# A change to a kernel

A Trainium2 kernel in Tile. Each change is traced through the code before it is run; then its result is given, and at the end why.

## The inputs

From the reference program:

~~~python
D_MODEL = 1024
BATCH = 1
SEQ = 512
DEPTH = 1
CTX_LEN = 256
GRID_W = 64
CHUNK = 64
N_DIR = 2
GLA_HEADS = 4
GLA_DK = 64
GLA_DV = 128
GLA_RANK = 16
GLA_TAU = 16.0
GLA_QK = GLA_HEADS * GLA_DK
GLA_V = GLA_HEADS * GLA_DV
GDN_HEADS = 4
GDN_DK = 128
GDN_DV = 128
GDN_QK = GDN_HEADS * GDN_DK
GDN_V = GDN_HEADS * GDN_DV
CONV_K = 3
CONV_CH = 2 * GDN_QK + GDN_V
EPS = 1e-6
SPLIT_SIZES = (GLA_QK, GLA_QK, GLA_V, GLA_V, N_DIR * GLA_RANK,
               GDN_QK, GDN_QK, GDN_V, GDN_V, N_DIR * GDN_HEADS, N_DIR * GDN_HEADS,
               2 * D_MODEL)
D_IN = sum(SPLIT_SIZES)
DEPTH_2 = 2
HEAD_DIM = 64
NSA_HEADS = 4
NSA_KV_HEADS = 1
CMP_LEN = 32
CMP_STRIDE = 16
CMP_HIDDEN = 128
SEL_BLOCK = 64
SEL_TOP = 16
NSA_WINDOW = 512
MLA_HEADS = 4
MLA_Q_RANK = 256
MLA_KV_RANK = 128
MLA_NOPE = 64
MLA_ROPE = 32
MLA_V = 64
ROPE_THETA = 10000.0
SWA_HEADS = 8
SWA_KV_HEADS = 1
SWA_WINDOW = 128
REL_BUCKETS = 32
REL_MAX_DIST = 512
N_BIAS_HEADS = NSA_HEADS + SWA_HEADS
NEG = -1e30
def setup_inputs(seed=0):
    out = dict(first_inputs(seed))
    for name, value in second_inputs(seed + 1).items():
        if name != "x":
            out[name + "_2"] = value
    return out
def setup_inputs(seed=0):
    import zlib
    import numpy as np
    out = dict(_drawn_inputs(seed))
    spreads = {}
    factors = {'c_ctx': 2.693,
     'gla_ub': 5.999,
     'gla_onorm': 4.464,
     'gdn_onorm': 4.427,
     'b_gate': 4.251,
     'mla_q_norm_2': 3.016,
     'swa_sinks_2': 6.147}
    for name, (base, spread) in spreads.items():
        noise = np.random.default_rng([zlib.crc32(name.encode()), seed]).standard_normal(out[name].shape)
        drawn = base * np.exp(spread * noise) if base else spread * noise
        out[name] = __import__('jax').numpy.asarray(drawn.astype(out[name].dtype))
    for name, factor in factors.items():
        out[name] = (out[name] * factor).astype(out[name].dtype)
    return out
~~~

## The kernel

This version passes the check below. Parts that the changes do not touch are left out, as marked.

~~~python
import math
from contextlib import ExitStack
from itertools import zip_longest
import numpy as np
import concourse.bass as bass
import concourse.tile as tile
from concourse import mybir
F32 = mybir.dt.float32
F32R = mybir.dt.float32r
I32 = mybir.dt.int32
AF = mybir.ActivationFunctionType
ALU = mybir.AluOpType
AX = mybir.AxisListType
PSUM = bass.MemoryType.PSUM
DRAM = bass.MemoryType.DRAM
P = 128
D = 1024
KT = D // P
T = 512
TC = 256
TA = T + TC
NT = T // P
NTC = TC // P
EPS = 1e-6
NEG = -1e30
X0 = TC
def const_tables():
    c = {}
    s, t = np.arange(P)[:, None], np.arange(64)[None, :]
    m = s % 64
    c["mx_f"] = np.where(t < m, 0.0, -NEG)
    c["mx_b"] = np.where(t > m, 0.0, -NEG)
    c["mn_f"] = np.where(m <= t, 0.0, NEG)
    c["mn_b"] = np.where(m >= t, 0.0, NEG)
    t = np.arange(P)[None, :]
    c["blk2"] = m // 32 == np.arange(2)[None]
    return {k: np.ascontiguousarray(v, np.float32) for k, v in c.items()}
def const_tables_gla():
    c = {}
    s, t = np.arange(P)[:, None], np.arange(P)[None, :]
    c["diag2"] = 2.0 * np.eye(P)
    for m in (64, 32, 16, 8, 4, 2, 1):
        c[f"gl{m}"] = (s // (2 * m) == t // (2 * m)) & (s // m != t // m)
    return {k: np.ascontiguousarray(v, np.float32) for k, v in c.items()}
def const_tables_tri():
    c = {}
    s, t = np.arange(P)[:, None], np.arange(P)[None, :]
    same = s // 64 == t // 64
    c["tri_f"] = same & (s <= t)
    c["tri_b"] = same & (s >= t)
    c["tri_a"] = same
    return {k: np.ascontiguousarray(v, np.float32) for k, v in c.items()}
def t5_bucket(d):
    d = np.maximum(d, 0)
    large = 16 + (np.log(np.maximum(d, 1).astype(np.float32) / np.float32(16))
                  / np.float32(math.log(512 / 16)) * np.float32(16)).astype(np.int32)
    return np.where(d < 16, d, np.minimum(large, 31))
# ... lines 58 to 80 left out
def packed(tables):
    at, n = {}, 0
    for name, v in tables.items():
        at[name] = (n, v.shape[1])
        n += v.shape[1]
    return at, n
TABLES = (const_tables(), *const_tables_2(), const_tables_gla(), const_tables_tri())
BANKS = {
    "sb": "CC", "mm": "A", "sm": "EBBE", "cm0": "ACCC", "cm1": "CCC", "tr": "D", "f": "B", "b": "C", "o": "DD",
    "g": "EE", "st": "EBCCDE", "s": "B", "ot": "C", "oo": "DE", "nv": "AA", "nk": "DC", "nc": "BDACEE",
    "nq": "B", "ng": "AAACE", "lq": "A", "lk": "A", "gb": "AABBCCDE", "sq": "A", "mp": "BA", "gp": "A",
    "lx": "AE", "ly": "B", "gt": "BD", "fa": "A", "fb": "A", "fc": "A", "mt": "BBDD", "ga": "A", "sn": "BBE",
    "on": "C", "no": "D", "sc": "ED", "oc": "EAE", "sl": "B", "ol": "C", "lo": "AD", "ro": "ABBADEBB"
}
class K:
    def __init__(self, tc, ins, ctx):
        self.tc, self.nc, self.ins, self.ctx = tc, tc.nc, ins, ctx
        self.n = 0
        self.flip = 0
        self.split_on = "PVV"
        self.step = 256
        self.tables = {}
        self.turn = {}
    def pool(self, name, bufs=1, space=None, stack=None, side=None):
        kw = {} if space is None else {"space": space}
        if side:
            kw["side"] = side
        return (stack or self.ctx).enter_context(self.tc.tile_pool(name=name, bufs=bufs, **kw))
    def t(self, pool, shape, dt=F32, tag=None, bufs=None):
        self.n += 1
        kw = {} if bufs is None else {"bufs": bufs}
        return pool.tile(list(shape), dt, tag=tag or f"t{self.n}", name=f"{tag or 't'}_{self.n}", **kw)
    def one(self, stack, shape, dt=F32, side=None):
        self.n += 1
        return self.t(self.pool(f"p{self.n}", stack=stack, side=side), shape, dt)
    def ps(self, name="sm"):
        self.turn[name] = self.turn.get(name, -1) + 1
        tags = BANKS[name]
        tag = tags[self.turn[name] % len(tags)]
        return self.t(self.psum, [P, 512], F32, tag=tag, bufs=1 + (tag in "ABC"))
    def load_tables(self, which, stack=None, side=None, rows=P, t=None):
        at, n = packed(TABLES[which])
        if t is None:
            t = self.t(self.pool(f"tables{which}", stack=stack, side=side), [P, n], F32)
        self.nc.sync.dma_start(t[:rows], self.ins[f"const{which}"][:rows])
        self.tables.update({name: t[:, a:a + m] for name, (a, m) in at.items()})
    def const(self, name):
        return self.tables[name]
def mm(k, out, lhsT, rhs, start=True, stop=True, **kw):
    return k.nc.tensor.matmul(out, lhsT, rhs, start=start, stop=stop, **kw)
def tr(k, out, in_):
    return k.nc.tensor.transpose(out, in_, k.ident[:in_.shape[0], :in_.shape[0]])
def flat(ap):
    names = " ".join(f"d{i}" for i in range(len(ap.shape)))
    return ap.rearrange(f"{names} -> ({names})") if len(ap.shape) > 1 else ap
def bc(ap, shape):
    return ap.to_broadcast(shape)
def split(k, raw, hi, lo):
    k.nc.scalar.copy(hi, raw)
    k.flip += 1
    eng = k.nc.gpsimd if k.split_on[k.flip % len(k.split_on)] == "P" else k.nc.vector
    eng.tensor_tensor(lo, raw, hi.bitcast(F32), op=ALU.subtract)
# ... lines 143 to 146 left out
        self.tiles = []
        gaps, at0 = [], 0
        for at, n in sorted((at, n) for _, n, at in pieces) + [(width, 0)]:
            if at > at0:
                gaps.append((at0, at))
            at0 = at + n
        for k0 in range(0, kt, self.per):
            n = min(self.per, kt - k0)
            raw = k.t(k.wpool, [P, n, width], F32, tag="wraw", bufs=k.w_bufs)
            hi, lo = home[k0 // self.per] if home else [k.t(k.wpool, [P, n, width], F32R, tag=tag, bufs=k.w_bufs)
                                                        for tag in ("whi", "wlo")]
            for g0, g1 in gaps:
                k.nc.gpsimd.memset(raw[:, :, g0:g1], 0.0)
            for col, m, at in pieces:
                k.nc.sync.dma_start(raw[:, :, at:at + m], w[:, k0:k0 + n, col:col + m])
            split(k, raw, hi, lo)
            self.tiles.append((hi, lo))
    def __call__(self, kt, c0, n):
        return [x[:, kt % self.per, c0:c0 + n] for x in self.tiles[kt // self.per]]
def three(k, out, a, b, first, last):
    (ahi, alo), (bhi, blo) = a, b
    mm(k, out, ahi, bhi, start=first, stop=False)
    mm(k, out, ahi, blo, start=False, stop=False)
    mm(k, out, alo, bhi, start=False, stop=last)
def project(k, w, h, n=T, c0=0, tag="mm", step=None):
    ps = k.ps(tag)
    h = [x if isinstance(x, list) else [x[:, kt] for kt in range(x.shape[1])] for x in h]
    m = len(h[0])
    step = step or k.step
    for a in range(0, n, step):
        b = min(a + step, n)
        for kt in range(m):
            three(k, ps[:, a:b], w(kt, c0, P), [x[kt][:, a:b] for x in h], kt == 0, kt == m - 1)
    return ps[:, :n]
def by_tokens(k, w, h, tt, n, ps):
    for kt in range(KT):
        three(k, ps[:, :n], [x[:, kt, tt * P:tt * P + P] for x in h], w(kt, 0, n), kt == 0, kt == KT - 1)
    return ps[:, :n]
def power(k, out, x, scale, eps):
    nc = k.nc
    nc.vector.tensor_scalar(out, x, scale, eps, op0=ALU.mult, op1=ALU.add)
    nc.gpsimd.tensor_tensor(out, out, k.mhalf[:out.shape[0], :out.shape[1]], op=ALU.pow)
def rms_rows(k, pool, x, n, tag):
    nc = k.nc
    junk = k.t(pool, [P, n], F32, tag="junk", bufs=2)
    ss = k.t(pool, [P, 1], F32, tag=tag + "ss", bufs=4)
    nc.scalar.activation(junk, x, AF.Square, accum_out=ss)
    r = k.t(pool, [P, 1], F32, tag=tag + "r", bufs=4)
    power(k, r, ss, 1.0 / n, EPS)
    return r
def setup(k):
    nc = k.nc
    k.cpool = k.pool("consts")
    k.dram = k.pool("dram", space=DRAM)
    k.psum = k.pool("psum", space=PSUM)
    k.wpool = k.pool("w")
    k.w_bufs = 4
    k.ident = k.t(k.cpool, [P, P], F32)
    k.mhalf = k.t(k.cpool, [P, 32], F32)
    nc.vector.memset(k.mhalf, -0.5)
    k.ones = k.t(k.cpool, [P, P], F32)
    nc.vector.memset(k.ones, 1.0)
def load_vectors(k, stack):
    nc, ins, pool = k.nc, k.ins, k.cpool
    first = [("c", "c", 8), ("c_ctx", "c_ctx", 8)]
    rows = [("b_mod", "b_mod", 24), ("norm_g", "norm_g", 8),
            ("b_gate", "b_gate", 16), ("gla_ub", "gla_ub", 4),
            ("q_norm", "mla_q_norm_2", 4), ("kv_norm", "mla_kv_norm_2", 2),
            ("gla_onorm", "gla_onorm", 1), ("gdn_onorm", "gdn_onorm", 1)]
    k.vec = {}
    tmp = k.pool("vec", stack=stack, side="right")
    def columns(names, queue):
        total = sum(n for _, _, n in names)
        st = k.t(tmp, [P, P])
        out = k.t(pool, [P, total])
        a = 0
        for name, src, n in names:
            queue.dma_start(st[a:a + n], flat(ins[src]).rearrange("(b p) -> b p", p=P))
            k.vec[name] = out[:, a:a + n]
            a += n
        ps = k.ps("st")
        tr(k, ps[:, :total], st[:total])
        nc.vector.tensor_copy(out, ps[:, :total])
        return out
    nc.scalar.dma_start(k.ident, ins["ident"])
    k.vec["cc"] = columns(first, nc.scalar)
    yield
    k.conv = columns([("conv", "gdn_conv", 108)], nc.gpsimd).rearrange("p (a b) -> p a b", b=12)
    columns(rows, nc.gpsimd)
    k.bgate2 = k.t(pool, [P, 16])
    nc.vector.tensor_scalar(k.bgate2, k.vec["b_gate"], 0.5, None, op0=ALU.mult)
    yield
def modulate(k, hx, hc, lhs, tab, tri, room):
    nc, ins = k.nc, k.ins
    V, A, G = nc.vector, nc.scalar, nc.gpsimd
    room = [r.rearrange("p a b c -> p (a b c)")[:, i:i + D] for r in room for i in range(0, r[0].size(), D)]
    with ExitStack() as es:
        vectors = load_vectors(k, es)
        next(vectors)
        pre = k.pool("pre", stack=es, side="right")
        xres = k.t(pre, [P, NT, D], F32)
        cres = k.t(pre, [P, NTC, D], F32)
        for dst, src, n in ((cres, ins["ctx"][0], NTC), (xres, ins["x"][0], NT)):
            for a in range(0, n, 2):
                nc.scalar.dma_start(dst[:, a:a + 2], src[a * P:(a + 2) * P].rearrange("(t p) d -> p t d", p=P))
        xT = k.t(pre, [P, KT, T], F32)
        cT = k.t(pre, [P, KT, TC], F32)
        sc = k.t(pre, [P, 16], F32)
        A.activation(sc, k.vec["cc"], AF.Tanh, scale=0.5)
        V.scalar_tensor_tensor(sc, sc, 1.0, k.vec["cc"], op0=ALU.add, op1=ALU.mult)
        wide = k.t(pre, [P, KT, 32], F32)
        G.memset(wide, 0.0)
        V.tensor_scalar(wide[:, :, 0:2], sc.rearrange("p (v kt) -> p kt v", v=2), 0.5, None, op0=ALU.mult)
        G.tensor_copy(lhs, wide[:, :, 0:2])
        next(vectors)
        mod = [(k.ps("mm")) for _ in range(2)]
        for j in range(2):
            for kt in range(0, KT, 2):
                for u in range(2):
                    w = room[(8 * j + kt + u) % len(room)].rearrange("p (a n) -> p a n", a=2)
                    c = u * D + 512 * j
                    nc.sync.dma_start(w, ins["w_mod"][0, kt * P:(kt + 2) * P, c:c + 512].rearrange("(a p) n -> p a n", p=P))
                    for a in range(2):
                        mm(k, mod[j][32 * u:32 * u + 32], wide[:, kt + a], w[:, a], kt + a == 0, kt + a == KT - 1)
        k.load_tables(4, t=tri)
        k.load_tables(0, t=tab)
        for src, n, dst in ((cres, NTC, cT), (xres, NT, xT)):
            for tt in range(n):
                r = rms_rows(k, pre, src[:, tt], D, "x")
                V.tensor_scalar(src[:, tt], src[:, tt], r, None, op0=ALU.mult)
            for kt in range(KT):
                ps = k.ps("st")
                for tt in range(n):
                    tr(k, ps[:, tt * P:(tt + 1) * P], src[:, tt, kt * P:(kt + 1) * P])
                (V.tensor_copy if kt % 2 else A.copy)(dst[:, kt], ps[:, :n * P])
        for j in range(2):
            modsb = k.t(pre, [64, 512], F32)
            V.tensor_copy(modsb, mod[j][:64])
            ps = k.ps("st")
            for b in range(4):
                tr(k, ps[:, b * 64:(b + 1) * 64], modsb[:, b * P:(b + 1) * P])
            half = ps[:, :256].rearrange("p (b u r) -> p u b r", b=4, u=2)
            bmod = k.vec["b_mod"][:, :16].rearrange("p (u b) -> p u b", u=2)[:, :, 4 * j:4 * j + 4]
            cols = k.t(pre, [P, 2, 2, 4], F32)
            for v in range(2):
                V.tensor_tensor(cols[:, v], half[:, :, :, v], bmod, op=ALU.add)
                V.scalar_tensor_tensor(cols[:, v, 1], cols[:, v, 1], 1.0, k.vec["norm_g"][:, 4 * j:4 * j + 4],
                                       op0=ALU.add, op1=ALU.mult)
            for v, src, (hi, lo) in ((1, cT, hc), (0, xT, hx)):
                for b in range(4):
                    kt = 4 * j + b
                    shift, scale = (cols[:, v, u, b:b + 1] for u in range(2))
                    A.activation(hi[:, kt], src[:, kt], AF.Identity, scale=scale, bias=shift)
                    V.tensor_scalar(src[:, kt], src[:, kt], scale, shift, op0=ALU.mult, op1=ALU.add)
                    (G if v or b == 3 else V).tensor_tensor(lo[:, kt], src[:, kt], hi[:, kt].bitcast(F32), op=ALU.subtract)
def silu2(k, out, x, tmp=None):
    tmp = out if tmp is None else tmp
    k.nc.scalar.activation(tmp, x, AF.Tanh, scale=0.5)
    k.nc.vector.scalar_tensor_tensor(out, tmp, 1.0, x, op0=ALU.add, op1=ALU.mult)
def first_block(k, es):
    spill = {n: k.t(k.dram, [m, P, T], F32) for n, m in (("ma", 8), ("bg", 4), ("mb", 8))}
    spill["gt"] = k.t(k.dram, [2, 512], F32)
    win = k.ins["w_in"][0]
    em = ExitStack()
    with ExitStack() as e0:
        rq = k.t(k.cpool, [P, NT, 4], F32)
        op = k.pool("o", stack=e0, side="right")
        with ExitStack() as e1:
            hx = [k.one(e1, [P, KT, T], F32R) for _ in range(2)]
            big = k.pool("fb", stack=e1)
            tab = k.t(big, [P, packed(TABLES[0])[1]])
            s = {"kn": k.t(big, [P, 6, 4, P], F32), "v": k.t(big, [P, 6, 4, P], F32),
                 "kc": k.t(big, [P, 4, TC], F32), "kq": k.t(big, [P, 4, 8, P], F32), "rq": rq}
            oa = k.t(op, [P, NT, 4, P], F32, tag="o", bufs=1)
            with ExitStack() as e2:
                hc = [k.one(e2, [P, KT, TC], F32R) for _ in range(2)]
                tri = k.one(e2, [P, 3 * P])
                lhs = k.t(big, [P, KT, 2], F32)
                modulate(k, hx, hc, lhs, tab, tri, [s[n] for n in ("kn", "v", "kq")])
                with ExitStack() as e3:
                    bias_rows(k, e3)
                cp = k.pool("conv", stack=e2)
                with ExitStack() as e3:
                    k.load_tables(3, e3, side="right")
                    lp = k.pool("gla", stack=e3, side="right")
                    gates = small_block(k, big, lp, win, hx, hc)
                    gla(k, lp, win, hx, hc, gates, oa, 0)
                    convs(k, cp, win, hx, hc, 0, s)
                    gla(k, lp, win, hx, hc, gates, oa, 1)
                convs(k, cp, win, hx, hc, 1, s)
            gp = k.pool("gdnp", stack=e0, side="right")
            gc = k.pool("gdnc", stack=e1, side="right")
            fp = k.pool("fill", stack=e1)
            ya = [k.one(e1, [P, 4, T], F32R) for _ in range(2)]
            k.split_on = "VP"
            gla_out(k, fp, win, hx, oa, ya)
            ob = k.t(op, [P, NT, 4, P], F32, tag="o", bufs=1)
            Ls = [k.t(gp, [P, 4, 6, 64], F32, tag="L", bufs=2) for _ in range(2)]
            AT = [gdn_scores(k, gp, gates, pp, s, Ls) for pp in range(2)]
            TT = [gdn_inverses(k, gp, gc, gates, d, Ls[d]) for d in range(2)]
            gdn_chains(k, gp, gc, gates, s, TT, AT, ob)
            residual_gate(k, gp, fp, lhs, spill)
            gdn_gates(k, fp, win, hx, spill)
            yb = gdn_gated(k, gp, gc, ob, rq, spill)
            fillers(k, fp, win, hx, ya, spill)
        k.h = [k.one(es, [P, KT, T], F32R) for _ in range(2)]
        x = k.t(k.pool("x", stack=es), [P, NT, D], F32)
        k.lpool = k.pool("layer", stack=es)
        k.nc.sync.dma_start(x, k.ins["x"][0].rearrange("(t p) d -> p t d", p=P))
        k.split_on = "V"
        finish = merge(k, em, yb, spill, x)
    finish()
    k.split_on = "PV"
    em.close()
    return x
def residual_gate(k, early, pool, lhs, spill):
    nc = k.nc
    V = nc.vector
    acc = k.t(early, [P, 2, T], F32, tag="X", bufs=1)
    for kt in range(KT):
        for j in range(2):
            w = k.t(k.wpool, [P, 512], F32, tag="wraw", bufs=k.w_bufs)
            nc.sync.dma_start(w, k.ins["w_mod"][0, kt * P:(kt + 1) * P, 2 * D + 512 * j:2 * D + 512 * j + 512])
            c = lhs[:, kt, 0:1]
            if kt == 0:
                V.tensor_scalar(acc[:, j], w, c, None, op0=ALU.mult)
            else:
                V.scalar_tensor_tensor(acc[:, j], w, c, acc[:, j], op0=ALU.mult, op1=ALU.add)
    ps = k.ps("mm")
    y, bias = (k.t(pool, [P, T], F32, tag="fill", bufs=2) for _ in range(2))
    for j in range(2):
        one = slice(32 * j, 32 * j + 1)
        mm(k, ps[one], k.ones[:, 0:1], acc[:, j])
        nc.sync.dma_start(bias[one], k.ins["b_mod"][0:1, 2 * D + 512 * j:2 * D + 512 * j + 512])
        V.tensor_tensor(y[one], ps[one], bias[one], op=ALU.add)
        nc.sync.dma_start(spill["gt"][j:j + 1], y[one])
def gdn_gates(k, pool, win, hx, spill):
    nc = k.nc
    for b in range(4):
        y = k.t(pool, [P, T], F32, tag="fill", bufs=2)
        silu2(k, y, project(k, Weights(k, win, [(3104 + P * b, P, 0)]), hx, T, tag="fa"))
        nc.sync.dma_start(spill["bg"][b], y)
def fillers(k, pool, win, hx, ya, spill):
    nc = k.nc
    for b in range(16):
        y = k.t(pool, [P, T], F32, tag="fill", bufs=2)
        ps = project(k, Weights(k, win, [(3632 + P * b, P, 0)]), hx, T, tag="fb")
        nc.scalar.activation(y, ps, AF.Tanh, bias=k.bgate2[:, b:b + 1], scale=0.5)
        if b < 8:
            if b % 2 == 0:
                w = Weights(k, k.ins["w_gla_out"][0], [(P * b, 256, 0)], kt=4, width=256)
            ps = project(k, w, ya, T, b % 2 * P, tag="fc")
            nc.vector.scalar_tensor_tensor(y, y, 1.0, ps, op0=ALU.add, op1=ALU.mult)
            nc.sync.dma_start(spill["ma"][b], y)
        else:
            nc.sync.dma_start(spill["mb"][b - 8], y)
def rows_out(k, mT, src, home, done, after=None):
    w = Weights(k, src, [(0, 512, 0)], width=512)
    ps = [k.ps("ro") for _ in range(NT)]
    for tt in range(NT):
        by_tokens(k, w, mT, tt, 512, ps[tt])
    w = Weights(k, src, [(512, 512, 0)], width=512, home=[[x[:, None] for x in h] for h in home])
    for tt in range(NT):
        done(tt, 0, ps[tt])
    for tt in range(NT + 1):
        if tt < NT:
            ps = k.ps("ro")
            by_tokens(k, w, mT, tt, 512, ps)
        if tt and after:
            after(tt - 1)
        if tt < NT:
            done(tt, 512, ps)
def gdn_gated(k, pool, small, ob, rq, spill):
    nc = k.nc
    V, A, G = nc.vector, nc.scalar, nc.gpsimd
    out = {}
    for half in (1, 0):
        hi = k.t(pool, [P, 1536], F32R, tag="L", bufs=2)[:, :D].rearrange("p (h n) -> p h n", h=4)
        lo = k.t(pool, [P, 4, 256], F32R, tag=("lt", "X")[half], bufs=1)
        ys = k.t(pool, [P, 6, 256], F32, tag=("TT", "row")[half], bufs=2 - half)[:, :4]
        nc.sync.dma_start(ys, spill["bg"][:, :, 256 * half:256 * half + 256].rearrange("h p n -> p h n"))
        for i in (2, 3) if half else (1, 0):
            ss, r2 = (k.t(small, [P, 4], F32, tag=tag, bufs=2) for tag in ("oss", "or2"))
            V.tensor_tensor(r2, rq[:, i], rq[:, i], op=ALU.mult)
            for h in range(4):
                junk = k.t(small, [P, 256], F32, tag="Y", bufs=2)[:, :P]
                A.activation(junk, ob[:, i, h], AF.Square, accum_out=ss[:, h:h + 1])
            V.tensor_tensor(ss, ss, r2, op=ALU.mult)
            power(k, ss, ss, 1.0 / P, EPS)
            V.tensor_tensor(ss, ss, rq[:, i], op=ALU.mult)
            V.tensor_tensor(ob[:, i], ob[:, i], bc(ss[:, :, None], [P, 4, P]), op=ALU.mult)
        for pp in range(2):
            heads = slice(2 * pp, 2 * pp + 2)
            ps = k.ps("mt")
            for n in range(4):
                tr(k, ps[:, n * P:(n + 1) * P], ob[:, 2 * half + n % 2, 2 * pp + n // 2])
            y4, p4 = (x.rearrange("p (n u j) -> p n u j", u=2, j=64)
                      for x in (ys[:, heads].rearrange("p h n -> p (h n)"), ps))
            for u in range(2):
                V.scalar_tensor_tensor(y4[:, :, u], p4[:, :, 1 - u], k.vec["gdn_onorm"][:, 0:1], y4[:, :, u],
                                       op0=ALU.mult, op1=ALU.mult)
            split(k, ys[:, heads], hi[:, heads], lo[:, heads])
        out[half] = hi, lo
    return out
def merge(k, es, yb, spill, x):
    nc, ins = k.nc, k.ins
    V, A, G = nc.vector, nc.scalar, nc.gpsimd
    mT = k.h
    gt, fg = (k.one(es, [P, D]) for _ in range(2))
    pool = k.pool("merge", stack=es)
    nc.scalar.dma_start(gt, flat(spill["gt"]).partition_broadcast(P))
    nc.scalar.dma_start(fg, ins["final_g"].partition_broadcast(P))
    norm_pre = vector_row(k, "norm_pre_2", 0)
    for half in (1, 0):
        ns = slice(256 * half, 256 * half + 256)
        for b in range(0, KT, 2):
            w = Weights(k, ins["w_gdn_out"][0], [(P * b, 256, 0)], kt=4, width=256)
            g, m = (k.t(pool, [P, 2, 256], F32, tag=tag, bufs=4) for tag in "gm")
            nc.sync.dma_start(g, spill["mb"][b:b + 2, :, ns].rearrange("b p n -> p b n"))
            nc.sync.dma_start(m, spill["ma"][b:b + 2, :, ns].rearrange("b p n -> p b n"))
            ps = k.ps("mp").rearrange("p (b n) -> p b n", b=2)
            for u in range(2):
                for kt in range(4):
                    three(k, ps[:, u], w(kt, u * P, P), [y[:, kt] for y in yb[half]], kt == 0, kt == 3)
            V.scalar_tensor_tensor(g, g, 1.0, ps, op0=ALU.add, op1=ALU.mult)
            G.tensor_tensor(m, m, g, op=ALU.add)
            split(k, m, mT[0][:, b:b + 2, ns], mT[1][:, b:b + 2, ns])
    def finish():
        wr = k.pool("wr", stack=es, side="right")
        home = [[k.t(wr, [P, T], F32R) for _ in range(2)] for _ in range(KT)]
        sq = k.t(pool, [P, NT, 2], F32)
        def done(tt, c, ps):
            t = k.t(pool, [P, T], F32, tag="g", bufs=4)
            V.scalar_tensor_tensor(t, ps, 0.25, gt[:, c:c + T], op0=ALU.mult, op1=ALU.mult)
            xs = x[:, tt, c:c + T]
            (V if c else G).tensor_tensor(xs, xs, t, op=ALU.add)
            A.activation(t, xs, AF.Square, accum_out=sq[:, tt, c // T:c // T + 1])
            if c:
                r = k.t(pool, [P, 1], F32, tag="mr", bufs=4)
                V.tensor_reduce(r, sq[:, tt], op=ALU.add, axis=AX.X)
                power(k, r, r, 1.0 / D, EPS)
                V.scalar_tensor_tensor(x[:, tt], x[:, tt], r, fg, op0=ALU.mult, op1=ALU.mult)
        rows_out(k, mT, ins["w_o"][0], home, done, lambda tt: to_features(k, x, norm_pre, k.h, tt))
    return finish
def gla_out(k, pool, win, hx, oa, ya):
    nc = k.nc
    V, A, G = nc.vector, nc.scalar, nc.gpsimd
    junk = k.t(pool, [P, T], F32, tag="fill", bufs=2)[:, :P]
    ss = k.t(pool, [P, 16], F32)
    for i in range(16):
        A.activation(junk, oa[:, i // 4, i % 4], AF.Square, accum_out=ss[:, i:i + 1])
    power(k, ss, ss, 1.0 / P, EPS)
    for i in range(NT):
        V.tensor_tensor(oa[:, i], oa[:, i], bc(ss[:, 4 * i:4 * i + 4, None], [P, 4, P]), op=ALU.mult)
    for h in range(4):
        y = k.t(pool, [P, T], F32, tag="fill", bufs=2)
        silu2(k, y, project(k, Weights(k, win, [(1024 + P * h, P, 0)]), hx, T, tag="gp"))
        ps = k.ps("gt")
        for i in range(NT):
            tr(k, ps[:, i * P:(i + 1) * P], oa[:, i, h])
        V.scalar_tensor_tensor(y, ps, k.vec["gla_onorm"][:, 0:1], y, op0=ALU.mult, op1=ALU.mult)
        split(k, y, ya[0][:, h], ya[1][:, h])
def softplus_tail(k, u, e):
    nc = k.nc
    for a, b in zip(u, e):
        nc.vector.scalar_tensor_tensor(b, a, -1.0, a, op0=ALU.mult, op1=ALU.max)
    for b in e:
        nc.scalar.activation(b, b, AF.Exp, scale=-1.0)
    for b in e:
        nc.scalar.activation(b, b, AF.Ln, bias=1.0)
def small_block(k, pool, lpool, win, hx, hc):
    nc, ins = k.nc, k.ins
    V, A, G = nc.vector, nc.scalar, nc.gpsimd
    g = {}
    w = Weights(k, win, [(1536, 32, 0), (3616, 16, 32)])
    sm = k.t(lpool, [48, TA], F32)
    pc = project(k, w, hc, TC, tag="sb")
    A.copy(sm[:, :X0], pc[:48])
    px = project(k, w, hx, T, tag="sb", step=512)
    A.copy(sm[:, X0:], px[:48])
    g["alr"] = sm[:32]
    up = k.t(lpool, [32, 512], F32)
    G.memset(up, 0.0)
    for d in range(2):
        nc.scalar.dma_start(up[16 * d:16 * d + 16, 256 * d:256 * d + 256], ins["gla_up"][0, d])
    g["up"] = up
    dtb = k.t(pool, [P, 2, 8], F32)
    for r, name in enumerate(("gdn_dt_bias", "gdn_a_log")):
        nc.scalar.dma_start(dtb[:, r], flat(ins[name]).partition_broadcast(P))
    ps = k.ps()
    pv = ps[:, :6 * 48].rearrange("p (t c) -> p t c", c=48)
    for t in range(6):
        tr(k, pv[:, t], sm[:, t * P:(t + 1) * P])
    beta = k.t(pool, [P, 6, 8], F32)
    A.activation(beta, pv[:, :, 32:40], AF.Tanh, scale=0.5)
    V.tensor_scalar(beta, beta, 0.5, 0.5, op0=ALU.mult, op1=ALU.add)
    g["beta"] = beta
    u = k.t(pool, [P, 6, 8], F32)
    V.tensor_tensor(u, pv[:, :, 40:48], bc(dtb[:, 0:1], [P, 6, 8]), op=ALU.add)
    e = k.t(pool, [P, 6, 8], F32)
    softplus_tail(k, [u], [e])
    V.scalar_tensor_tensor(u, u, 0.0, e, op0=ALU.max, op1=ALU.add)
    A.activation(dtb[:, 1], dtb[:, 1], AF.Exp)
    V.scalar_tensor_tensor(u, u, -1.0, bc(dtb[:, 1:2], [P, 6, 8]), op0=ALU.mult, op1=ALU.mult)
    uf = u.rearrange("p a b -> p (a b)")
    ps = k.ps()
    tot = ps[:, 0:48].rearrange("p (a b) -> p a b", b=8)
    mm(k, ps[:, 0:48], k.const("tri_a"), uf)
    mm(k, ps[:, 48:96], k.const("tri_f"), uf)
    mm(k, ps[:, 96:144], k.const("tri_b"), uf)
    ps2 = k.ps()
    mm(k, ps[:, 144:192], k.ones[:64], uf[:64])
    mm(k, ps2[:, :48], k.ones[64:], uf[64:])
    gam = k.t(pool, [P, 6, 8], F32)
    for d in range(2):
        V.tensor_copy(gam[:, :, 4 * d:4 * d + 4],
                      ps[:, 48 + 48 * d:96 + 48 * d].rearrange("p (a b) -> p a b", b=8)[:, :, 4 * d:4 * d + 4])
    g["gam"] = gam
    ekl = k.t(pool, [P, 6, 8], F32)
    V.tensor_tensor(ekl, tot, gam, op=ALU.subtract)
    V.tensor_scalar(ekl, ekl, 0.0, None, op0=ALU.min)
    A.activation(ekl, ekl, AF.Exp)
    g["ekl"] = ekl
    neg = k.t(pool, [P, 6, 8], F32)
    A.activation(neg, gam, AF.Exp)
    swap = k.t(pool, [P, 6, 8], F32)
    for u in range(2):
        G.tensor_copy(swap[64 - 64 * u:128 - 64 * u], neg[64 * u:64 * u + 64])
    g["swap"] = swap
    V.tensor_scalar(neg, neg, -1.0, None, op0=ALU.mult)
    g["neg"] = neg
    egl = k.t(pool, [P, 2, 6, 8], F32)
    A.activation(egl[:, 0].rearrange("p a b -> p (a b)"), ps[:, 144:192], AF.Exp)
    A.activation(egl[:, 1].rearrange("p a b -> p (a b)"), ps2[:, :48], AF.Exp)
    g["egl"] = egl
    gT = k.t(lpool, [P, TA], F32, tag="a3", bufs=2)[:8]
    for a, n in ((0, 4), (4, 2)):
        ps = k.ps()
        for t in range(n):
            tr(k, ps[:8, t * P:(t + 1) * P], gam[:, a + t])
        V.tensor_copy(gT[:, a * P:(a + n) * P], ps[:8, :n * P])
    g["rows"] = k.t(k.dram, [2, 8, 6, 64], F32)
    for u in range(2):
        nc.sync.dma_start(g["rows"][u], gT.rearrange("p (t u j) -> p u t j", u=2, j=64)[:, u])
    return g
def gla(k, pool, win, hx, hc, g, oa, b):
    nc, ins = k.nc, k.ins
    V, A, G = nc.vector, nc.scalar, nc.gpsimd
# ... lines 595 to 614 left out
    A.copy(kT[:, :X0], project(k, w, hc, TC, tag="ga"))
    A.copy(kT[:, X0:], project(k, w, hx, T, tag="ga", step=512 if b == 0 else 256))
    w = Weights(k, win, [(P * b, P, 0)])
    qT = k.t(pool, [P, T], F32, tag="aqT", bufs=1)
    A.activation(qT, project(k, w, hx, T, tag="ga", step=512 if b == 0 else 256), AF.Copy, scale=0.125)
    v = k.t(pool, [P, 6, 2, P], F32, tag="av", bufs=1)
    w = Weights(k, win, [(512 + 256 * b, 256, 0)], width=256)
    for t in range(6):
        h, tt = (hc, t) if t < 2 else (hx, t - 2)
        A.copy(v[:, t].rearrange("p h e -> p (h e)"), by_tokens(k, w, h, tt, 256, k.ps("ga")[:, :256]))
    kh = []
# ... lines 626 to 636 left out
        tiles = (0, 1, 2, 3, 4) if d == 0 else (1, 0, 5, 4, 3)
# ... lines 638 to 650 left out
        ht, tiles = kh[d]
# ... lines 652 to 721 left out
def conv_block(k, pool, win, hx, hc, blk, y, out, bank):
    nc = k.nc
    V, A, G = nc.vector, nc.scalar, nc.gpsimd
    w = Weights(k, win, [(1568 + P * blk, P, 0)])
    if hc is not None:
# ... lines 727 to 730 left out
        A.copy(pad[:, 1:TC + 1], project(k, w, hc, TC, tag=bank))
        acc = y[:, :X0]
        for j in (1, 0, 2):
            s = k.conv[:, 3 + j, blk:blk + 1]
            if j == 1:
                V.tensor_scalar(acc, pad[:, j:j + TC], s, None, op0=ALU.mult)
            else:
                V.scalar_tensor_tensor(acc, pad[:, j:j + TC], s, acc, op0=ALU.mult, op1=ALU.add)
        silu2(k, acc, acc, th[:, :X0])
    pad = k.t(pool, [P, 10, 66], F32, tag="xpad", bufs=2)
    G.memset(pad[:, 0:1], 0.0)
    G.memset(pad[:, 9:10], 0.0)
    G.memset(pad[:, 1:9, 0:1], 0.0)
    G.memset(pad[:, 1:9, 65:66], 0.0)
    ps = project(k, w, hx, T, tag=bank).rearrange("p (r c) -> p r c", c=64)
    A.copy(pad[:, 1:9, 1:65], ps)
    def tap(j):
        return pad[:, j // 3:j // 3 + 8, j % 3:j % 3 + 64], k.conv[:, j, blk:blk + 1]
    acc = y[:, -T:].rearrange("p (r c) -> p r c", c=64)
    part = k.t(pool, [P, T], F32, tag="th", bufs=1).rearrange("p (r c) -> p r c", c=64)
    A.activation(acc, ps, AF.Copy, scale=tap(4)[1])
    for n, j in enumerate((0, 1, 2)):
        src, c = tap(j)
# ... lines 754 to 762 left out
    for j in (3, 5, 6, 7, 8):
        src, c = tap(j)
        V.scalar_tensor_tensor(acc, src, c, acc, op0=ALU.mult, op1=ALU.add)
    V.tensor_tensor(acc, acc, part, op=ALU.add)
    a, b = y[:, -T:], k.t(pool, [P, T], F32, tag="th", bufs=1)
    if out is not None:
        a, b = (z.rearrange("p (t i) -> p t i", i=P) for z in (a, b))
    silu2(k, a if out is None else out, a, b)
def by_tile(ap):
    return ap.rearrange("p (t a) (b j) -> p t (a b) j", a=2, b=2)
def convs(k, pool, win, hx, hc, pp, s):
    nc = k.nc
    V, A, G = nc.vector, nc.scalar, nc.gpsimd
    kn, v, kc, kq, rq = (s[n] for n in ("kn", "v", "kc", "kq", "rq"))
    for hd in (2 * pp, 2 * pp + 1):
        y = k.t(pool, [P, TA], F32, tag="y", bufs=2)
        conv_block(k, pool, win, hx, hc, 4 + hd, y, None, f"cm{pp}")
        rk = k.t(pool, [P, 6], F32, tag="rk", bufs=2)
        for a, n in ((0, 2), (2, 4)):
# ... lines 782 to 798 left out
    for hd in (2 * pp, 2 * pp + 1):
        y = k.t(pool, [P, TA], F32, tag="y", bufs=2)
        conv_block(k, pool, win, hx, hc, 8 + hd, y, None, f"cm{pp}")
        for a, n in ((0, 2), (2, 4)):
            ps = k.ps("tr")
# ... lines 804 to 806 left out
    for hd in (2 * pp, 2 * pp + 1):
        y = k.t(pool, [P, TA], F32, tag="y", bufs=2)
        q = by_tile(kq[:, hd])[:, :, 1:3].rearrange("p t u j -> p t (u j)")
        conv_block(k, pool, win, hx, None, hd, y[:, :T], q, f"cm{pp}")
        ps = k.ps("tr")
        for t in range(NT):
# ... lines 813 to 820 left out
def gdn_scores(k, pool, g, pp, s, Ls):
    nc = k.nc
    V, A, G = nc.vector, nc.scalar, nc.gpsimd
    kc, kq = s["kc"], s["kq"]
    def part(u):
        return slice(64 * u, 64 * u + 64)
    hv = "p (h t j) -> p h t j"
    rows = k.t(pool, [P, 2, 2, 6, 64], F32, tag="row", bufs=1)
    for d in range(2):
        for u in range(2):
            nc.sync.dma_start(rows[part(u), d].rearrange("p h t j -> p (h t j)"),
                              flat(g["rows"][u, 4 * d + 2 * pp:4 * d + 2 * pp + 2]).partition_broadcast(64))
    KK = k.t(pool, [P, 2, 6, 64], F32, tag="KK", bufs=1)
    KQ = k.t(pool, [P, 2, 4, 64], F32, tag="KQ", bufs=1)
    tag = "g" if pp == 0 else "tr"
    ps = k.ps(tag)
    pv = ps[:, :256].rearrange(hv, h=2, t=2)
    for h in range(2):
        for c in range(4):
            kk = kc[:, 2 * pp + h, 64 * c:64 * c + 64]
            mm(k, pv[part(c % 2), h, c // 2], kk, kk)
    A.copy(KK[:, :, :2], pv)
    for tp in range(2):
        ps = k.ps(tag)
        pv = ps.rearrange(hv, h=2, t=2)
        for h in range(2):
            for t in range(2):
                for u in range(2):
                    c = kq[:, 2 * pp + h, 4 * tp + 2 * t + u]
                    mm(k, pv[part(u), h, t], c[:, 64 * u:64 * u + 64], c)
        for u in range(2):
            A.copy(KK[part(u), :, 2 + 2 * tp:4 + 2 * tp], pv[part(u), :, :, 64 * u:64 * u + 64])
            V.tensor_copy(KQ[part(u), :, 2 * tp:2 * tp + 2], pv[part(u), :, :, 64 - 64 * u:128 - 64 * u])
    AT = k.t(pool, [P, 2, 2, 4, 64], F32, tag="AT", bufs=2)
    def each(name, d):
        return bc(g[name][:, :, 4 * d + 2 * pp:4 * d + 2 * pp + 2].rearrange("p t h -> p h t")[:, :, :, None],
                  [P, 2, 6, 64])
    for d in range(2):
        row = rows[:, d]
        V.tensor_tensor(row, row, each("gam", d), op=ALU.subtract)
        L = Ls[d][:, 2 * pp:2 * pp + 2]
        V.tensor_tensor(L.rearrange("p h t j -> p (h t) j"), row.rearrange("p h t j -> p (h t) j"),
                        bc(k.const("mx_" + "fb"[d])[:, None], [P, 12, 64]), op=ALU.max)
        A.activation(L, L, AF.Exp, scale=-1.0)
        G.tensor_tensor(L, L, each("beta", d), op=ALU.mult)
        V.tensor_tensor(L, L, KK, op=ALU.mult)
        V.tensor_tensor(AT[:, d], row[:, :, 2:], bc(k.const("mn_" + "fb"[d])[:, None, None], [P, 2, 4, 64]), op=ALU.min)
        A.activation(AT[:, d], AT[:, d], AF.Exp)
        G.tensor_tensor(AT[:, d], AT[:, d], KQ, op=ALU.mult)
    return AT
def gdn_inverses(k, pool, late, g, d, L):
    nc = k.nc
    V, A, G = nc.vector, nc.scalar, nc.gpsimd
    tags = ("g", "f") if d == 0 else ("tr", "g")
    at = [0]
    def ps_():
        at[0] += 1
        return k.ps(tags[at[0] % len(tags)])
    quarters = [slice(32 * q, 32 * q + 32) for q in range(4)]
    diag = k.t(late, [P, 32, 32], F32, tag="diag", bufs=1)
    G.memset(diag[:, 24:], 0.0)
    for q, ps in enumerate(quarters):
        A.copy(diag[ps, :24], L.rearrange("p h t j -> p (h t) j")[ps, :, 32 * (q % 2):32 * (q % 2) + 32])
    lt = k.t(pool, [P, 32, 32], F32, tag="lt", bufs=1)
    V.transpose(lt.rearrange("p i j -> p j i") if d == 0 else lt, diag.rearrange("p n j -> p j n"))
    X = k.t(pool, [P, 32, 32], F32, tag="X", bufs=1)
    o = k.t(late, [P, 256], F32, tag="Y", bufs=2)
    G.memset(X, 0.0)
    G.memset(X.rearrange("p i j -> p (i j)")[:, ::33], 1.0)
    for j in range(31):
        n = 31 - j
        p = o[:, :n * (j + 1)].rearrange("p (i j) -> p i j", j=j + 1)
        V.tensor_tensor(p, bc(lt[:, j + 1:, j:j + 1], [P, n, j + 1]), bc(X[:, j:j + 1, :j + 1], [P, n, j + 1]),
                        op=ALU.mult)
        V.tensor_tensor(X[:, j + 1:, :j + 1], X[:, j + 1:, :j + 1], p, op=ALU.subtract)
    turned = [k.t(pool, [P, 32, 32], F32, tag=tag, bufs=1) for tag in ("lt", "row")]
    for w in (1, 0):
        src = X if w == (1 - d) else X.rearrange("p i j -> p j i")
        V.transpose(turned[1 - w].rearrange("p n j -> p j n"), src)
    cmp = [turned[1 - w][:, :24] for w in range(2)]
    beta = g["beta"][:, :, 4 * d:4 * d + 4].rearrange("p t h -> p h t")
    bm = k.t(late, [P, 24, 2], F32, tag="bm", bufs=2)
    G.tensor_tensor(bm.rearrange("p (h t) b -> p h t b", h=4), bc(beta[:, :, :, None], [P, 4, 6, 2]),
                    bc(k.const("blk2")[:, None, None, :], [P, 4, 6, 2]), op=ALU.mult)
    TT = k.t(pool, [P, 4, 6, 64], F32, tag="TT", bufs=2)
    G.tensor_tensor(TT.rearrange("p h t (b j) -> p (h t) b j", b=2), bc(cmp[1][:, :, None, :], [P, 24, 2, 32]),
                    bc(bm[:, :, :, None], [P, 24, 2, 32]), op=ALU.mult)
    jb, ib = (0, 1) if d == 0 else (1, 0)
    rows_j, rows_i = ([quarters[2 * u + b] for u in range(2)] for b in (jb, ib))
    Ln = L.rearrange("p h t j -> p (h t) j")
    for pp in range(2):
        yps, d2 = (ps_()[:, :384].rearrange("p (n j) -> p n j", j=32) for _ in range(2))
        Y = k.t(late, [P, 12, 32], F32, tag="Yt", bufs=2)
        for n in range(12):
            for u in range(2):
                mm(k, yps[rows_j[u], n], Ln[rows_i[u], 12 * pp + n, 32 * jb:32 * jb + 32], cmp[1][rows_i[u], 12 * pp + n])
        for ps in rows_j:
            A.mul(Y[ps], yps[ps], -1.0)
        for n in range(12):
            for u in range(2):
                mm(k, d2[rows_j[u], n], cmp[0][rows_j[u], 12 * pp + n], Y[rows_j[u], n])
        heads = slice(2 * pp, 2 * pp + 2)
        for ps in rows_j:
            V.tensor_tensor(TT[ps, heads, :, 32 * ib:32 * ib + 32], d2[ps].rearrange("p (h t) j -> p h t j", h=2),
                            bc(beta[ps, heads, :, None], [32, 2, 6, 32]), op=ALU.mult)
    return TT
def gdn_chains(k, early, pool, g, s, TTs, ATs, ob):
    nc = k.nc
    V, A, G = nc.vector, nc.scalar, nc.gpsimd
# ... lines 930 to 932 left out
    turn = {(0, name): [k.t(pool, [P, 2, P], F32) for _ in range(2)] for name in "fb"}
    kk, kv = (k.t(early, [P, n, 2, P], F32, tag=tag, bufs=1) for n, tag in ((3, "KK"), (2, "KQ")))
    turn[1, "f"] = [kk[:, 0], kk[:, 1]]
    turn[1, "b"] = [kv[:, 0], kv[:, 1]]
    def two(ps):
        return ps[:, :2 * P].rearrange("p (h e) -> p h e", h=2)
    def chunk(pp, step, d, name):
        TT, AT = TTs[d], ATs[pp]
# ... lines 941 to 949 left out
        if step > 0:
            S = state[pp, name]
# ... lines 952 to 1010 left out
def second_block(k, x, out):
    k.step = 512
    with ExitStack() as es:
        k.load_tables(1, es)
        bias, sbias = load_bias(k, k.pool("bias", stack=es))
        pool = k.pool("b2", stack=es)
        k.cmp = [k.t(pool, [P, P], F32) for _ in range(NT)]
        for t in k.cmp:
            k.nc.gpsimd.memset(t, 0.0)
        for l in range(2):
            layer(k, pool, l, x, bias, sbias, out if l == 1 else None)
def bias_rows(k, es):
# ... lines 1023 to 1026 left out
    nc.scalar.dma_start(rb, ins["rel_bias_2"])
    lhs = k.t(tp, [33, 12], F32)
    nc.vector.memset(lhs, 1.0)
    ps = k.ps()
    tr(k, ps[:32, :12], rb)
    nc.vector.tensor_copy(lhs[:32], ps[:32, :12])
    k.bias_dram = []
    for name, h0, nh, width in (("hot", 0, 4, T), ("hots", 4, 8, 256)):
        n = width + P
        row = k.t(tp, [8, T + P], F32)
        for a in range(0, n, 512):
            m = min(512, n - a)
            ps = k.ps()
            mm(k, ps[:nh, :m], lhs[:, h0:h0 + nh], k.const(name)[:33, a:a + m])
            nc.vector.tensor_copy(row[:nh, a:a + m], ps[:nh, :m])
        flatrow = k.t(k.dram, [nh, n], F32)
# ... lines 1043 to 1047 left out
def load_bias(k, pool):
    out = []
    for many, nh, width in k.bias_dram:
        t = k.t(pool, [P, nh, width], F32)
        k.nc.sync.dma_start(t, bass.AP(tensor=many.tensor, offset=many.offset + P - 1,
                                       ap=[[width + P - 1, P], [P * (width + P), nh], [1, width]]))
        out.append(t)
    return out
def vector_row(k, name, l):
    g = k.t(k.lpool, [P, D], F32, tag=name, bufs=1)
    k.nc.scalar.dma_start(g, k.ins[name][l].partition_broadcast(P))
    return g
# ... lines 1060 to 1074 left out
def layer(k, pool, l, x, bias, sbias, out):
    nc, ins = k.nc, k.ins
    V, A, G = nc.vector, nc.scalar, nc.gpsimd
    win = ins["w_in_2"][l]
# ... lines 1079 to 1088 left out
    for n, tag, at in ((4, "aq", 0), (2, "kd", 0), (2, "kl", 0), (3, "cT", 1), (2, "cq", 1), (2, "wq", 1), (1, "wkv", 1)):
# ... lines 1090 to 1094 left out
    def done(tt, c, ps):
        V.tensor_tensor(u[tt][:, c:c + T], ps, norm_post[:, c:c + T], op=ALU.mult)
        junk = k.t(pool, [P, T], F32, tag="X", bufs=7)
        A.activation(junk, ps, AF.Square, accum_out=sq[:, tt, c // T:c // T + 1])
        if c:
            ss = k.t(pool, [P, 1], F32, tag="ss", bufs=4)
            V.tensor_reduce(ss, sq[:, tt], op=ALU.add, axis=AX.X)
            power(k, ss, ss, 1.0 / D, 4 * EPS)
            V.scalar_tensor_tensor(x[:, tt], u[tt], ss, x[:, tt], op0=ALU.mult, op1=ALU.add)
            if out is not None:
                nc.sync.dma_start(out[tt * P:(tt + 1) * P], x[:, tt])
    rows_out(k, h, ins["w_out_2"][l], home, done,
             None if out is not None else lambda tt: to_features(k, x, norm_pre, h, tt))
def rotated(k, pool, ps):
    V = k.nc.vector
    rope = k.const("rope")
    a, b = (k.t(pool, [P, T], F32, tag="w2k", bufs=2)[:96] for _ in range(2))
    V.tensor_tensor(a[64:], ps[64:96], rope[64:96], op=ALU.mult)
    V.tensor_tensor(b[64:], ps[96:], rope[96:], op=ALU.mult)
    V.tensor_tensor(a[64:], a[64:], b[64:], op=ALU.add)
    return a
def compress(k, pool, l, kv):
    nc, ins = k.nc, k.ins
    V, A, G = nc.vector, nc.scalar, nc.gpsimd
# ... lines 1119 to 1164 left out
def gate_block(k, win, h, blk, mix):
    w = Weights(k, win, [(1708 + P * blk, P, 0)])
    silu2(k, mix[blk], project(k, w, h, tag="gb"))
def gated(k, blk, o, mix):
    k.nc.vector.tensor_tensor(mix[blk], mix[blk], o, op=ALU.mult)
def stacked(k, dst, ps, u, scale):
    a, b = (slice(64 * v, 64 * v + 64) for v in (u, 1 - u))
    k.nc.scalar.activation(dst[a], ps[a], AF.Copy, scale=scale)
    k.nc.vector.scalar_tensor_tensor(dst[b], ps[a], scale, dst[a].bitcast(F32), op0=ALU.mult, op1=ALU.subtract)
def doubled(k, hi, lo, ps, u):
    a, b = (slice(64 * v, 64 * v + 64) for v in (u, 1 - u))
    for c in (a, b):
        k.nc.scalar.copy(hi[c], ps[a])
    for c in (a, b):
        k.nc.vector.tensor_tensor(lo[c], ps[a], hi[a].bitcast(F32), op=ALU.subtract)
def scores(k, pool, pairs, mask, scale, first, acc, tag="s"):
    n = pairs[0][1].shape[1]
    ps = k.ps(tag)
    for j, (qT, kT) in enumerate(pairs):
        mm(k, ps[:, :n], qT, kT, j == 0, j == len(pairs) - 1)
    X = k.t(pool, [P, T], F32, tag="X", bufs=7)
    k.nc.vector.tensor_tensor_reduce(X[:, :n], ps[:, :n], mask, scale=-scale, scalar=first, op0=ALU.add,
                                     op1=ALU.min, accum_out=acc)
    return X[:, :n]
def soft(k, X, acc, total):
    k.nc.scalar.activation(X, X, AF.Exp, bias=acc, scale=-1.0, accum_out=total)
def turned(k, pool, X, norm, tag="ot"):
    k.nc.vector.tensor_scalar(X, X, norm, None, op0=ALU.mult)
    n = X.shape[1] // P
    ps = k.ps(tag)
    for j in range(n):
        tr(k, ps[:, j * P:(j + 1) * P], X[:, j * P:(j + 1) * P])
    pt = k.t(pool, [P, T], F32, tag="pt", bufs=4)
    k.nc.scalar.copy(pt[:, :n * P], ps[:, :n * P])
    return [pt[:, j * P:(j + 1) * P] for j in range(n)]
def products(k, o, qs, terms):
    for j in range(len(terms[0])):
        for u in range(2):
            v, p = terms[u][j]
            mm(k, o[64 * u:64 * u + 64, qs], v, p, j == 0, j == len(terms[u]) - 1)
def nsa(k, pool, l, win, h, bias, mix):
    nc, ins = k.nc, k.ins
    V, A, G = nc.vector, nc.scalar, nc.gpsimd
# ... lines 1208 to 1233 left out
    for b in range(2):
        gate_block(k, win, h, b, mix)
        o = k.ps("no")
        for i in range(NT):
# ... lines 1238 to 1242 left out
            for u in range(2):
# ... lines 1244 to 1248 left out
                X = k.cmp[i][:, 64 * u:64 * u + 64]
# ... lines 1250 to 1264 left out
            ps = k.ps("on")
# ... lines 1266 to 1275 left out
def latent(k, pool, l, win, h, mix):
    nc, ins = k.nc, k.ins
    V, A, G = nc.vector, nc.scalar, nc.gpsimd
# ... lines 1279 to 1311 left out
    for b in range(2):
# ... lines 1313 to 1333 left out
        for i in range(NT):
            qs = slice(i * P, (i + 1) * P)
            terms = []
            for u in range(2):
                mx = k.t(pool, [P, 1], F32, tag="mx", bufs=6)
                sm = k.t(pool, [P, 1], F32, tag="sum", bufs=6)
                X = scores(k, pool, [(qf[:, u, qs], kf[:, u, :(i + 1) * P])],
# ... lines 1341 to 1346 left out
def sliding(k, pool, l, win, h, sbias, mix):
    nc, ins = k.nc, k.ins
    V, A, G = nc.vector, nc.scalar, nc.gpsimd
# ... lines 1350 to 1352 left out
    for g in range(2):
# ... lines 1354 to 1360 left out
        for i in range(NT):
# ... lines 1362 to 1367 left out
            for w in range(2):
                for u in range(2):
# ... lines 1370 to 1372 left out
                    X = scores(k, pool, [(qs[w][:, u, t], k.ck[0][:, ks]), (qs[w][:, u, t], k.ck[1][:, ks])],
# ... lines 1374 to 1400 left out
_NAMES = ['x', 'c', 'ctx', 'c_ctx', 'w_mod', 'b_mod', 'norm_g', 'w_in', 'gla_up', 'gla_ub', 'gla_onorm',
# ... lines 1402 to 1404 left out
def extra_inputs():
    c = {f"const{i}": np.concatenate(list(t.values()), axis=1) for i, t in enumerate(TABLES)}
    return {"ident": np.eye(P, dtype=np.float32), **c}
def body(tc, ins, out):
    with ExitStack() as es:
        k = K(tc, ins, es)
        setup(k)
        x = first_block(k, es)
        second_block(k, x, out)
def kernel(**inputs):
# ... lines 1415 to 1419 left out
    ins = {n: nc.dram_tensor(n, a.shape, mybir.dt.from_np(a.dtype), kind="ExternalInput").ap()
           for n, a in arrays.items()}
    out = nc.dram_tensor("out", (1, T, D), F32, kind="ExternalOutput").ap()
# ... lines 1423 to 1427 left out
~~~

## The check

Each version is built for the chip and then run in the instruction-level simulator with its race detector on. The run must end, and the outputs must be finite and agree with the reference within bounds. A version can fail by a data race, a semaphore race, a deadlock, NaN or inf, wrong values, a read of memory that it has not written, or a refusal by the build. The simulator fills memory that was never written with NaN and refuses most reads of bytes that still belong to an earlier tile. Tile gives a tile its slot at its first write; tiles of one tag take their slots in the order in which the code first writes them, while other ready work may be reordered; a deadlock over slots is found when the kernel is built. The race detector takes semaphore waits and drains, with what follows from them, as order. Queue order serves between TensorE's matmuls and transposes, except in the row-tile case below; on another engine it does not order a compute instruction's write after an earlier compute instruction's read, whatever the distance. It also counts as data races, when nothing orders them, two engines on one PSUM bank and 32-partition quadrant, reads included; two matmuls from different row tiles of one tiling mode into one bank and quadrant; and two Pool instructions in which different Q7 cores both read or both write the same 16 partitions, the cores being counted from each operand's start partition. A wait on an engine's compute instruction covers its earlier compute instructions. Most reads of SBUF or PSUM bytes last written under another tensor's name are refused, padding included.

## Change 1, to the kernel above

~~~diff
--- before.py
+++ after.py
@@ -345,10 +345,10 @@
             AT = [gdn_scores(k, gp, gates, pp, s, Ls) for pp in range(2)]
             TT = [gdn_inverses(k, gp, gc, gates, d, Ls[d]) for d in range(2)]
             gdn_chains(k, gp, gc, gates, s, TT, AT, ob)
-            residual_gate(k, gp, fp, lhs, spill)
+            acc = k.t(gp, [P, 2, T], F32, tag="X", bufs=1)
             gdn_gates(k, fp, win, hx, spill)
             yb = gdn_gated(k, gp, gc, ob, rq, spill)
-            fillers(k, fp, win, hx, ya, spill)
+            fillers(k, fp, win, hx, lhs, acc, ya, spill)
         k.h = [k.one(es, [P, KT, T], F32R) for _ in range(2)]
         x = k.t(k.pool("x", stack=es), [P, NT, D], F32)
         k.lpool = k.pool("layer", stack=es)
@@ -359,10 +359,9 @@
     k.split_on = "PV"
     em.close()
     return x
-def residual_gate(k, early, pool, lhs, spill):
+def residual_gate(k, acc, pool, lhs, spill):
     nc = k.nc
     V = nc.vector
-    acc = k.t(early, [P, 2, T], F32, tag="X", bufs=1)
     for kt in range(KT):
         for j in range(2):
             w = k.t(k.wpool, [P, 512], F32, tag="wraw", bufs=k.w_bufs)
@@ -386,9 +385,11 @@
         y = k.t(pool, [P, T], F32, tag="fill", bufs=2)
         silu2(k, y, project(k, Weights(k, win, [(3104 + P * b, P, 0)]), hx, T, tag="fa"))
         nc.sync.dma_start(spill["bg"][b], y)
-def fillers(k, pool, win, hx, ya, spill):
+def fillers(k, pool, win, hx, lhs, acc, ya, spill):
     nc = k.nc
     for b in range(16):
+        if b == 12:
+            residual_gate(k, acc, pool, lhs, spill)
         y = k.t(pool, [P, T], F32, tag="fill", bufs=2)
         ps = project(k, Weights(k, win, [(3632 + P * b, P, 0)]), hx, T, tag="fb")
         nc.scalar.activation(y, ps, AF.Tanh, bias=k.bgate2[:, b:b + 1], scale=0.5)
~~~

### Trace

1. Hunks.
- Hunk 1, `first_block`: the call to `residual_gate` is replaced by `acc = k.t(gp, [P, 2, T], F32, tag="X", bufs=1)`. `fillers` now receives `lhs` and `acc`. Touches pool `gp`, tag "X".
- Hunk 2, `residual_gate`: takes `acc` as an argument; its own tile() call goes. Body unchanged: 16 "wraw" tiles, one PSUM "mm" tile (tag A), two "fill" tiles, `spill["gt"]`.
- Hunk 3, `fillers`: calls `residual_gate` at `b == 12`, which is after `gdn_gates` and `gdn_gated` in code order.

2. Users of tag "X" in `gp`, one slot. In `gdn_inverses(k, gp, gc, ...)`: `X = k.t(pool, [P, 32, 32], F32, tag="X", bufs=1)`, once for d=0 and once for d=1. Then `acc`. In `gdn_gated(k, gp, gc, ...)`: `lo = k.t(pool, [P, 4, 256], F32R, tag=("lt", "X")[half], bufs=1)`, so half=1 takes "X" and half=0 takes "lt". All are 4096 bytes per partition, so the slot does not grow. The "X" tag of the second block belongs to pool "b2". The rest of `gdn_chains` is left out; its printed tags in `early` are "KK" and "KQ".

3. Which tile gets the slot first? The tile() call for `acc` still precedes that of `lo`, but a slot is given at the first write, and tiles of one tag are first written in code order.
- Before: X(d=0), X(d=1), `acc` (`V.tensor_scalar(acc[:, j], w, c, ...)` at kt=0), then `lo` half 1 (in `split(k, ys[:, heads], hi[:, heads], lo[:, heads])`). `acc` was released after `mm(k, ps[one], k.ones[:, 0:1], acc[:, j])` for j=1, and `lo` followed.
- After: `gdn_gated` runs before `fillers`, so `lo` half 1 is written first, at pp=0. The first write of `acc` comes at b=12 and must wait for the release of `lo`.

4. When is `lo` half 1 released? It is returned as `yb[1]` and read only in `merge`: `three(k, ps[:, u], w(kt, u * P, P), [y[:, kt] for y in yb[half]], ...)`, for half=1, b=0, 2, 4, 6. The `mm(k, out, ahi, blo, ...)` of b=6, u=1, kt=3 is the last reader. So `acc` needs all four half-1 trips of matmuls in `merge`.

5. Do those matmuls need anything behind `acc`? First path, tag "wraw", `k.w_bufs = 4`. The 16 `w` tiles of `residual_gate` are first written before the `raw` tiles of fillers b=12..15 and of `merge`. Tiles w(0,0), w(0,1), w(1,0), w(1,1) fill the four slots. Their readers: w(0,j) by the `tensor_scalar` that first writes `acc[:, j]`, and w(1,j) by the `scalar_tensor_tensor` that reads `acc[:, j]`. None can run without the "X" slot, so w(2,0) gets no slot. `merge` builds `Weights(k, ins["w_gdn_out"][0], ...)` with `raw = k.t(k.wpool, ..., tag="wraw", bufs=k.w_bufs)`, written later in the tag's order. Its b=0 weights never load, and even the first matmul on `yb[1]` cannot start. The cycle: `acc` waits on `lo`, `lo` on the merge matmuls, these on "wraw", "wraw" on `acc`.

6. Second path, independent of "wraw". `y, bias` in `residual_gate` take both "fill" slots in order: `bias` by its DMA, `y` by `V.tensor_tensor(y[one], ps[one], bias[one])`, which needs the matmul on `acc`. Fillers b=12..15 write "fill" tiles after these, so `spill["mb"][4..7]` waits on `acc`. In `merge`, b=4 loads `g` from `spill["mb"][4:6]`. "mp" is "BA": b=0 B, b=2 A, b=4 B, b=6 A. Tag A is also first written earlier by the "mm" tile of `residual_gate`, whose matmul reads `acc`; the b=2 tile of tag A stands behind it in write order. That blocks the b=2 matmuls on `yb[1]` as well.

7. Could reordering free the cycle? Only ready work moves, and the order of first writes within a tag is fixed. `acc` cannot go ahead of `lo` in "X", and the merge weights cannot go ahead of the 16 `w` tiles in "wraw". The cycle holds on every schedule.

8. Remaining places. `lhs` lives in `big` (stack e1), and `fillers` is called inside e1, so the read of `lhs[:, kt, 0:1]` is still in scope; `G.tensor_copy(lhs, wide[:, :, 0:2])` wrote it. `spill["gt"]` is written before `merge` reads it in code order. The "fill" tile of b=12 is created after `residual_gate` returns, and each earlier `y` ends with its spill DMA, so two slots would suffice. Operands, engines and shapes are unchanged; the "mm" turn count is the same, always tag A.

9. Weighing. The arithmetic is unchanged and scope is sound. The swap of first writes in the single "X" slot puts `acc` behind a tile held until `merge`, while `merge` needs "wraw" and tag A slots queued behind `acc`. This is a slot cycle, certain, and expected to be reported as a deadlock at build.

Verdict before the run: it deadlocks (chance of passing: 5 in 100).

### Result

The version deadlocked.

~~~text
DeadlockException: Deadlock detected!
Tile X_961_5237 (needed by I-6632, InstTensorScalarPtr from kernel.py::371) is waiting for a slot of tag 'X' of pool 'gdnp' (bufs=1); all of that tag's slots are held by X_995_5499.
Tile wraw_1160_6642 (needed by I-6643, InstDMACopy from kernel.py::368) is waiting for a slot of tag 'wraw' of pool 'w' (bufs=4); all of that tag's slots are held by wraw_1156_6630, wraw_1157_6633, wraw_1158_6636, wraw_1159_6639.
If the tiles on a line above must be live at the same time, raise bufs= for their tag or give some of them another tag.
  line 1424, in kernel: with tile.TileContext(nc, schedule_with_timeline_sim=True) as tc:
~~~

## Trying a fix

Steps 3 to 5 found it: X_961_5237 is `acc`, X_995_5499 is `lo` of half 1, and wraw_1160_6642 is w(2,0), behind wraw_1156 to wraw_1159. `acc` needs a slot not held until `merge`; "row" was last held by `ys` of half 1, finished inside `gdn_gated`.

~~~diff
--- before.py
+++ after.py
@@ -346,5 +346,5 @@
             TT = [gdn_inverses(k, gp, gc, gates, d, Ls[d]) for d in range(2)]
             gdn_chains(k, gp, gc, gates, s, TT, AT, ob)
-            acc = k.t(gp, [P, 2, T], F32, tag="X", bufs=1)
+            acc = k.t(gp, [P, 2, T], F32, tag="row", bufs=1)
             gdn_gates(k, fp, win, hx, spill)
             yb = gdn_gated(k, gp, gc, ob, rq, spill)
~~~

The last readers of `ys` of half 1 are the `split` calls in `gdn_gated`, which need nothing from `residual_gate`. `acc` can then be written, the four "wraw" tiles drain, and "fill" and bank tag A follow. `acc` takes 4096 bytes per partition against 6144 for "row", so no pool grows. The main risk is a second fault that the late position of `residual_gate` hid; the printed lines show none, so passing is likely. Chance of passing: 90 in 100.

The patched version passed the check.

The run confirms that no slot cycle remains and that the values agree; the patched version was not run on a chip. The patch cures the fault and keeps `residual_gate` at `b == 12`. With tag "row", the first write of `acc` has to wait until the `split` calls of `gdn_gated` have read `ys` of half 1. No other printed place needs mending. No speed was measured.

## Why change 1 failed

The rule that decides the case is Tile's: a tile gets its slot at its first write, not at the tile() call, and tiles of one tag are first written in code order.

In the passing kernel `residual_gate` ran before `gdn_gated`: `acc` took the "X" slot first and gave it up after `mm(k, ps[one], k.ones[:, 0:1], acc[:, j])`.

On a chip. The build stops while the instructions are being ordered, so no program exists and nothing reaches a chip.

The trace in hindsight. Steps 3 to 5 decided it, and they hold. Step 2 rested on the left-out lines of `gdn_chains` adding no "X" tile; the message does not contradict it. Step 6's paths through "fill" and PSUM tag A are not named in the message; they are further arms of the same wait on `acc`. As step 6 tells it, the "fill" path does not by itself hold up a matmul on `yb[1]`: `g` of b=4 is read only by the `scalar_tensor_tensor` after the matmuls of b=4, and b=6 takes tag A, which has two slots. The tag A path does hold up the b=2 matmuls. The patched version keeps those lines, and with `acc` free of `lo` they do not block. The pass also settles step 8: two "fill" slots suffice and `lhs` is still in scope.

To carry over. When code that first writes a tile is moved later while its tile() call stays in place, list the first writes of that tag in code order and find the last reader of the tile that now comes before it. Check whether that reader needs anything that waits for the moved code: data that it writes, or a slot of another tag, such as "wraw", that queues behind its tiles.
